# A change to a kernel

A Trainium2 kernel in raw Bass. Each change is traced through the code before it is run; then its result is given, and at the end why.

## The inputs

From the reference program:

~~~python
D_MODEL = 1024
BATCH = 1
SEQ = 1024
DEPTH = 1
EPS = 1e-6
MEM_LEN = 256
SSM_WIDTH = D_MODEL // 2
SSM_GROUP = 16
SSM_GROUPS = SSM_WIDTH // SSM_GROUP
SSM_STATE = 64
SGU_WIDTH = D_MODEL // 2
SGU_HEADS = 4
SGU_HEAD_DIM = SGU_WIDTH // SGU_HEADS
CHUNK = 128
XA_HEADS = 4
XA_HEAD_DIM = 128
XA_WIDTH = XA_HEADS * XA_HEAD_DIM
N_BRANCHES = 3
BRANCH_WIDTH = 512
IN_COLS = SSM_WIDTH + 2 * SGU_WIDTH + XA_WIDTH
N_GROUPS = 8
EXPERTS_PER_GROUP = 8
N_EXPERTS = N_GROUPS * EXPERTS_PER_GROUP
TOP_K = 2
D_FF_EXPERT = D_MODEL // 2
MOE_BLOCK = 128
kernel_name = "hybrid_s5_gmlp_memxattn_hmoe"
~~~

The reference program's inputs, by name, type and shape:

~~~text
x: float32 [1, 1024, 1024]
mem: float32 [1, 256, 1024]
g_mix: float32 [1, 1024]
g_mem: float32 [1, 1024]
w_in: float32 [1, 1024, 2048]
w_gate: float32 [1, 1024, 3072]
b_gate: float32 [1, 3072]
lam_re: float32 [1, 32, 64]
lam_im: float32 [1, 32, 64]
log_dt: float32 [1, 32]
b_re: float32 [1, 32, 64, 16]
b_im: float32 [1, 32, 64, 16]
c_re: float32 [1, 32, 16, 64]
c_im: float32 [1, 32, 16, 64]
d_skip: float32 [1, 512]
w_glu: float32 [1, 512, 1024]
b_glu: float32 [1, 1024]
g_sgu: float32 [1, 512]
w_spatial: float32 [1, 4, 128, 128]
b_spatial: float32 [1, 4, 128]
w_kv: float32 [1, 1024, 1024]
w_branch: float32 [1, 3, 512, 1024]
w_out: float32 [1, 1024, 1024]
g_ffn: float32 [1, 1024]
w_group: float32 [1, 1024, 8]
b_group: float32 [1, 8]
w_router: float32 [1, 1024, 64]
b_router: float32 [1, 64]
w1: float32 [1, 64, 1024, 512]
w3: float32 [1, 64, 1024, 512]
w2: float32 [1, 64, 512, 1024]
g_final: float32 [1024]
~~~

## The kernel

This version passes the check below. Parts that the changes do not touch are left out, as marked.

~~~python
from contextlib import ExitStack
import math
import concourse.bass as bass
from concourse import mybir
F32 = mybir.dt.float32
I32 = mybir.dt.int32
U32 = mybir.dt.uint32
ALU = mybir.AluOpType
ACT = mybir.ActivationFunctionType
AX = mybir.AxisListType
P = 128
D = 1024
KD = D // P
T = 1024
NT = T // P
HALF = 512
MEM = 256
NM = MEM // P
W = 512
KW = W // P
HEADS = 4
G = 32
GH = 16
NP_ = 64
PAIRS = G // 2
STEP = 8
CH = T // STEP
QUADS = 4
QP = PAIRS // QUADS
NG, PER = 8, 8
E = NG * PER
FF = 512
CAP = 32
QUARTERS = P // CAP
SLOTS = 4
TURNS = E // SLOTS
COLS = T // CAP
PICKS = 4
UNITS = E + 2 * T // CAP
SLOT_UNITS = TURNS + 2 * T // CAP
FIRST = 1000
ROUTES = E + NG
EPS = 1e-6
N_SSM, N_BIAS = 18, 6
UP_INC = 16 * 2
ANG, SIN, COS = 14, 30, 32
ROUND = 1.5 * 2 ** 23
TURN_MID = 0.0019350051879882812
TURN_LOW = 2 * math.pi - 6.28125 - TURN_MID
QK_SCALE = 128 ** -0.5
def bc(ap, axis, n):
    x = ap.unsqueeze(axis)
    shape = list(x.shape)
    shape[axis] = n
    return x.broadcast_to(shape)
class Steps:
    def __init__(self, eng, sem):
        self.eng, self.sem, self.base, self.n = eng, sem, 0, 0
    def __call__(self, ins):
        ins.then_inc(self.sem, 1)
        self.n += 1
        self.eng.wait_ge(self.sem, self.base + self.n)
    def enter(self, i, per):
        self.kept = self.base + self.n
        self.base, self.n = self.kept + i * per, 0
    def leave(self, turns, per):
        assert self.n == per, (self.n, per)
        self.base, self.n = self.kept + turns * per, 0
def program(nc, x, mem, g_mix, g_mem, w_in, w_gate, b_gate, lam_re, lam_im, log_dt, b_re, b_im,
            c_re, c_im, d_skip, w_glu, b_glu, g_sgu, w_spatial, b_spatial, w_kv, w_branch, w_out,
            g_ffn, w_group, b_group, w_router, b_router, w1, w3, w2, g_final, out):
    ctx = ExitStack()
    with ctx:
        def sb(name, shape, dt=F32):
            return ctx.enter_context(nc.sbuf_tensor(name, shape, dt))
        def sem(name):
            return ctx.enter_context(nc.semaphore(name))
        act_bank = [ctx.enter_context(nc.psum_tensor(f"act_bank{i}", [P, 512], F32)) for i in range(4)]
        dve_bank = [ctx.enter_context(nc.psum_tensor(f"dve_bank{i}", [P, 512], F32)) for i in range(4)]
# ... lines 80 to 102 left out
        var = sb("var", [P, 8])
        rstd = sb("rstd", [P, 8])
        consts = sb("consts", [P, 2])
        soft = sb("soft", [P, 2, 3, HEADS])
        token_id = sb("token_id", [P, NT], I32)
        no_token = sb("no_token", [CAP, 1], I32)
        table_row = sb("table_row", [P, 2, NT], I32)
        y_row = sb("y_row", [P, 2, NT], I32)
        choice_w = sb("choice_w", [P, 2, NT])
        spans = sb("spans", [1, 3, SLOTS * TURNS], I32)
        tokens = sb("tokens", [CAP, SLOTS, COLS], I32)
        gather_idx = sb("gather_idx", [CAP, 1], I32)
        nT = norm_store[:, :].rearrange("p (k t) -> p k t", k=KD)
        nT_phase = norm_store[:, :].rearrange("p (k c s) -> p k s c", k=KD, s=STEP)
        h_late = norm_store[:, :].rearrange("p (i d) -> p i d", i=NT)
        x_rows = mid_store[:, :].rearrange("p (i d) -> p i d", i=NT)
        XC = mid_store[:, 0:4096].rearrange("c (g n) -> c g n", g=G)
        XC_phase = mid_store[:, 0:4096].rearrange("c (g s h) -> c s g h", g=G, s=STEP)
        YC_phase = mid_store[:, 4096:8192].rearrange("c (s w) -> c s w", s=STEP)
        YC = mid_store[:, 4096:8192].rearrange("c (s g j h) -> c g j s h", s=STEP, j=PAIRS, g=2)
        CO = [unit[n][:, 0:PAIRS * 9 * GH].rearrange("p (j t h) -> p j t h", j=PAIRS, t=9) for n in (4, 9)]
# ... lines 124 to 138 left out
        KT = unit[10][0:GH, :].rearrange("h (g t) -> h g t", g=G)
        prep_tmp = unit[10][:, :]
        UT = [unit[10][:, 1024 * s:1024 * (s + 1)].rearrange("p (g c) -> p g c", g=2 * QP) for s in range(2)]
# ... lines 142 to 146 left out
        def tiles(n, k):
            return unit[n][:, :].rearrange("p (k n) -> p k n", k=k)
# ... lines 149 to 171 left out
        ones = unit[9][:, 3776:3904]
# ... lines 173 to 177 left out
        n_units, ends, first_unit, all_ends = (late[:, 144 + E * n:144 + E * (n + 1)] for n in range(4))
# ... lines 179 to 194 left out
        FQ, DQ = FF // QUARTERS, D // QUARTERS
        xg = gain_b[0:CAP, :]
        xT = gain_a[:, 0:256].rearrange("p (k t) -> p k t", k=KD)
        silu_g = gain_a[:, 256:384]
        hid = gain_a[:, 384:512]
        hidT = gain_a[:, 512:640].rearrange("p (j t) -> p j t", j=QUARTERS)
        y_rows = [lane_row[:, 0:DQ], lane_row[:, DQ:2 * DQ], now[:, 0:DQ], now[:, DQ:2 * DQ]]
        y_bank = [act_bank[1], act_bank[2], act_bank[3], dve_bank[2]]
# ... lines 203 to 206 left out
        xf_dram = nc.dram_tensor("xf_rows", [T, D], F32, kind="Internal").ap()
        h_dram = nc.dram_tensor("h_rows", [T, D], F32, kind="Internal").ap()
        table_dram = nc.dram_tensor("expert_token_table", [E * T, 1], I32, kind="Internal").ap()
        table_of = table_dram.rearrange("(e p n) a -> e p (n a)", e=E, p=CAP)
        y_dram = nc.dram_tensor("unit_results", [UNITS * CAP, D], F32, kind="Internal").ap()
# ... lines 212 to 239 left out
        merged, xf_made, xf_stored = sem("merged"), sem("xf_made"), [sem(f"xf_stored{s}") for s in range(2)]
        table_cleared, routed, table_filled = sem("table_cleared"), sem("routed"), sem("table_filled")
        table_blank, tile_routed, rows_picked, weighted = (
            sem("table_blank"), sem("tile_routed"), sem("rows_picked"), sem("weighted"))
        tokens_loaded = [sem(f"tokens_loaded{s}") for s in range(SLOTS)]
        group_max, group_sum, hot_made = sem("group_max"), sem("group_sum"), sem("hot_made")
        tokens_cleared = sem("tokens_cleared")
        up_loaded = [sem(f"up_loaded{s}") for s in range(SLOTS)]
        down_loaded = [sem(f"down_loaded{s}") for s in range(SLOTS)]
        per_slot = {n: [sem(f"{n}{s}") for s in range(SLOTS)] for n in
                    ("gu_ready", "silu_ready", "hid_ready",
                     "hid_turned", "hidT_ready", "y_ready", "y_drained", "y_stored")}
        picked = [sem(f"picked{b}") for b in range(PICKS)]
        pick_used, out_root, out_rstd, out_scaled = (
            sem("pick_used"), sem("out_root"), sem("out_rstd"), sem("out_scaled"))
        out_made = [sem(f"out_made{z}") for z in range(2)]
        out_stored = [sem(f"out_stored{b}") for b in range(PICKS)]
        act_jobs, dve_jobs = {}, {}
        def plan(jobs, name, n):
            jobs[name] = sum(c for _, c in jobs.values()), n
        for family, rows in (
# ... lines 261 to 269 left out
        def job(jobs, name, i=0):
            return jobs[name][0] + i
        def jobs_end(jobs, name):
            return jobs[name][0] + jobs[name][1]
        def out_job(i):
            return job(dve_jobs, "out", 2 * i if i < 2 else 4 * i - 3)
        def logits_job(i):
            return job(dve_jobs, "out", 4 * i + 4 if i < NT - 1 else 4 * i + 2)
        def rank_job(i):
            return job(dve_jobs, "out", 4 * i + 7 if i < NT - 2 else 29 + 2 * (i - NT + 2))
        last_of = range(E - SLOTS, E)
        def each_unit(eng, body, enter=None):
            with eng.Fori(0, TURNS) as t:
                for s in range(SLOTS):
                    at = bass.ds(t * SLOTS + s, 1)
                    first = eng.value_load(spans[0:1, 0, at], min_val=0, max_val=SLOT_UNITS)
                    end = eng.value_load(spans[0:1, 1, at], min_val=0, max_val=SLOT_UNITS)
                    shift = eng.value_load(spans[0:1, 2, at], min_val=0, max_val=UNITS)
                    if enter:
                        enter(s, t)
                    with eng.Fori(first, end) as c:
                        u = nc.s_assert_within(c + shift, 0, UNITS - 1, skip_runtime_bounds_check_because=(
                            "the units of all experts are at most UNITS"))
                        body(c, s, u, t, first)
        block = ctx.enter_context(nc.Block())
        @block.sync
        def _(sp):
            x_tiles = x[0].rearrange("(i p) d -> i p d", p=P)
            for i in range(NT):
                sp.dma_start(x_rows[:, i], x_tiles[i]).then_inc(x_row_loaded[i], 16)
            def columns(w, a, n):
                return w[:, a:a + n].rearrange("(k p) n -> p k n", p=P)
            sp.dma_start(w_ssm, columns(w_in[0], 0, W)).then_inc(w_loaded["ssm"], 16)
            for n, v in enumerate((lam_re, lam_im)):
# ... lines 304 to 350 left out
            def gate_weights(m, s):
                for i in range(3):
                    sp.dma_start(w_gate_s[s][:, :, i], m(gate_cols)[i]).then_inc(gate_loaded[s], 16)
            def branch_weights(m, s):
                for i in range(3):
                    sp.dma_start(w_br_s[s][:, i], m(branch_cols)[i]).then_inc(gate_loaded[s], 16)
# ... lines 357 to 368 left out
                    def tile_m(a):
                        return a[bass.ds(2 * t + s, 1)].rearrange("m i p k c -> (m i) p k c")
# ... lines 371 to 376 left out
            def expert_up(w_up, s, halves=(0, 1)):
                for z in halves:
                    sp.dma_start(w13[s][:, z].rearrange("p k n -> p (k n)"),
                                 w_up[z].rearrange("e (p k) n -> p (e k n)", p=P)).then_inc(up_loaded[s], 16)
            def expert_down(w_down, s):
                sp.dma_start(w2s[s], w_down.rearrange("e (k p) n -> p (e k) n", p=P)).then_inc(down_loaded[s], 16)
            def expert(at):
                return (w1[0][at], w3[0][at]), w2[0][at]
            sp.wait_ge(merged, 2 * KD)
# ... lines 386 to 393 left out
            for e in range(2):
                up, down = expert(bass.ds(e, 1))
                expert_up(up, e)
                expert_down(down, e)
# ... lines 398 to 405 left out
            sp.wait_ge(dve_filled, out_job(NT - 1) + 2)
            up, down = expert(bass.ds(2, 1))
            expert_up(up, 2)
            expert_down(down, 2)
            up, down = expert(bass.ds(3, 1))
            expert_up(up, 3, halves=(0,))
            for s in range(2):
                sp.wait_ge(h_stored[s], 16 * (NT // 2))
                sp.wait_ge(xf_stored[s], 16 * (NT // 2))
            sp.wait_ge(act_filled, jobs_end(act_jobs, "xfT"))
            expert_down(down, 3)
            sp.wait_ge(rows_picked, 1)
            expert_up(up, 3, halves=(1,))
            def refill(e, s):
                first = sp.value_load(spans[0:1, 0, bass.ds(e, 1)], min_val=0, max_val=SLOT_UNITS)
                up, down = expert(bass.ds(e, 1))
                sp.wait_ge(per_slot["gu_ready"][s], first)
                sp.dma_start(tokens[:, s], table_of[bass.ds(e, 1)].rearrange("e p n -> (e p) n")
                             ).then_inc(tokens_loaded[s], 16)
                expert_up(up, s)
                sp.wait_ge(per_slot["y_ready"][s], first)
                expert_down(down, s)
            with sp.Fori(1, TURNS) as t:
                for s in range(SLOTS):
                    refill(t * SLOTS + s, s)
            last = sp.value_load(spans[0:1, 1, E - SLOTS:E - SLOTS + 1], min_val=0, max_val=SLOT_UNITS)
            sp.wait_ge(per_slot["gu_ready"][0], last)
            for i in range(NT):
                sp.dma_start(h_late[:, i], h_dram[i * P:(i + 1) * P]).then_inc(h_loaded[i], 16)
            sp.wait_ge(per_slot["y_ready"][0], last)
            sp.dma_start(final_gain, bc(g_final, 0, P)).then_inc(gain_loaded["final"], 16)
            for i in range(NT):
                b = i % PICKS
                sp.wait_ge(out_made[i % 2], i // 2 + 1)
                sp.dma_start(out[0].rearrange("(i p) d -> i p d", p=P)[i], mix_out[b]).then_inc(out_stored[b], 16)
            for b in range(PICKS):
                sp.wait_ge(out_stored[b], 16 * NT // PICKS)
        @block.gpsimd
        def _(pool):
# ... lines 445 to 453 left out
            for z in range(2):
                rows = (E + z * (UNITS - E) // 2) * CAP
                for n in range(2):
                    a = rows + n * 4 * P
                    pool.dma_start(y_dram[a:a + 4 * P].rearrange("(p b) d -> p (b d)", p=P), unit[6][:, :]
                                   ).then_inc(results_cleared, 16)
            nc.gpsimd.iota(token_id[:, :], [[P, NT]], base=0, channel_multiplier=1).then_inc(masks_made, 1)
            blank = now.bitcast(I32)
            nc.gpsimd.memset(no_token[:, :], T).then_inc(masks_made, 1)
            nc.gpsimd.memset(blank, T).then_inc(table_blank, 1)
            pool.wait_ge(table_blank, 1)
            pool.dma_start(table_dram.rearrange("(p n) a -> p (n a)", p=P), blank).then_inc(table_cleared, 16)
            def complex_mul(o, x, y, tmp):
                for dst, a, b, op in ((tmp[0], x[0], y[0], ALU.mult), (tmp[1], x[1], y[1], ALU.mult),
                                      (tmp[2], x[0], y[1], ALU.mult), (tmp[3], x[1], y[0], ALU.mult),
                                      (o[0], tmp[0], tmp[1], ALU.subtract), (o[1], tmp[2], tmp[3], ALU.add)):
                    step(nc.gpsimd.tensor_tensor(dst, a, b, op))
# ... lines 471 to 473 left out
            def double_phases(have):
                for a in range(0, have, 32):
                    n = min(32, have - a)
                    complex_mul([phase[r][:, :, have + a:have + a + n] for r in range(2)],
                                [phase[r][:, :, have - 1:have].broadcast_to([P, PAIRS, n]) for r in range(2)],
                                [phase[r][:, :, a:a + n] for r in range(2)],
                                [b[:, 0:PAIRS * n].rearrange("p (j c) -> p j c", j=PAIRS) for b in phase_tmp])
# ... lines 481 to 508 left out
            with pool.Fori(0, KD // 2) as t:
                for s in range(2):
                    pool.wait_ge(act_drained, t * 12 + (job(act_jobs, "gates", 6 * s + 6) - 12))
                    nc.gpsimd.tensor_copy(gate_bias_now[:, s], gate_bias[:, :, bass.ds(2 * t + s, 1)].rearrange(
                        "p i m -> p (i m)")).then_inc(gate_bias_picked, 1)
            pool.wait_ge(dve_filled, jobs_end(dve_jobs, "branches"))
            step(nc.gpsimd.memset(ones, 1.0))
            nc.gpsimd.affine_select(out=lower, in_=ones, compare_op=ALU.is_gt, fill=0.0, base=0,
                                    pattern=[[1, P]], channel_multiplier=-1).then_inc(masks_made, 1)
            nc.gpsimd.iota(rev, [[-1, E]], base=FIRST, channel_multiplier=0,
# ... lines 519 to 522 left out
            for i in range(NT):
                pool.wait_ge(tile_routed, i + 1)
                for c in range(2):
                    pool.indirect_dma_start(
                        table_dram, bass.IndirectOffsetOnAxis(ap=table_row[:, c, i:i + 1], axis=0),
                        token_id[:, i:i + 1], None).then_inc(table_filled, 16)
            pool.wait_ge(tokens_cleared, 1)
            pool.wait_ge(routed, 1)
            def gather(idx, u):
                pool.wait_ge(tok_turned, u + 1)
                pool.nop(nofuse=True)
                nc.gpsimd.tensor_copy(gather_idx[:, :], idx).then_inc(idx_copied, 1)
                pool.wait_ge(idx_copied, u + 1)
                pool.nop(nofuse=True)
                pool.indirect_dma_start(xg, None, xf_dram,
                                        bass.IndirectOffsetOnAxis(ap=gather_idx[:, 0:1], axis=0),
                                        bounds_check=T - 1, oob_is_err=False).then_inc(tok_gathered, 16)
            def unit_work(c, s, u, t, first):
                column = nc.s_assert_within(c - first, 0, COLS - 1, skip_runtime_bounds_check_because=(
                    "an expert has at most T tokens"))
                gather(tokens[:, s, bass.ds(column, 1)], u)
            def expert_tokens(s, t):
                pool.wait_ge(tokens_loaded[s], (t + 1) * 16)
                pool.nop(nofuse=True)
            each_unit(pool, unit_work, expert_tokens)
            units = (pool.value_load(spans[0:1, 1, E - 1:E], min_val=0, max_val=SLOT_UNITS)
                     + pool.value_load(spans[0:1, 2, E - 1:E], min_val=0, max_val=UNITS))
            gather(no_token[:, :], units)
            last = [pool.value_load(spans[0:1, 1, e:e + 1], min_val=0, max_val=SLOT_UNITS) for e in last_of]
            for s in range(SLOTS):
                pool.wait_ge(per_slot["y_stored"][s], last[s] * (16 * QUARTERS) + 16 * QUARTERS)
            pool.nop(nofuse=True)
            def pick(i):
                b = i % PICKS
                if i >= PICKS:
                    pool.wait_ge(pick_used, i - PICKS + 1)
                for c in range(2):
                    pool.indirect_dma_start(y_pick[b][c], None, y_dram,
                                            bass.IndirectOffsetOnAxis(ap=y_row[:, c, i:i + 1], axis=0)
                                            ).then_inc(picked[b], 16)
            for i in range(PICKS):
# ... lines 564 to 573 left out
        def _(pe):
            def act_bank_for(n):
                if n >= 4:
                    pe.wait_ge(act_drained, n - 3)
                return act_bank[n % 4]
            def dve_bank_for(n):
                if n >= 4:
                    pe.wait_ge(dve_drained, n - 3)
                return dve_bank[n % 4]
            def accumulate(out_, pairs, first=True):
                for n, (stationary, moving) in enumerate(pairs):
                    ins = nc.tensor.matmul(out_, stationary, moving, start=first and n == 0,
                                           stop=n == len(pairs) - 1)
                return ins
            def turn(bank, blocks, rows=P):
                for n, block_ in enumerate(blocks):
                    ins = nc.tensor.transpose(bank[:, n * rows:(n + 1) * rows], block_, ident[0:rows, 0:rows])
                return ins
            pe.wait_ge(consts_made, 3)
            for i in range(NT):
                pe.wait_ge(row_normed[i % 2], i // 2 + 1)
                bank = act_bank_for(job(act_jobs, "x", i))
                turn(bank, [x_rows[:, i, k * P:(k + 1) * P] for k in range(4)]).then_inc(act_filled, 1)
                bank = dve_bank_for(job(dve_jobs, "x", i))
                turn(bank, [x_rows[:, i, k * P:(k + 1) * P] for k in range(4, 8)]).then_inc(dve_filled, 1)
            pe.wait_ge(act_drained, NT)
            pe.wait_ge(dve_drained, NT)
# ... lines 601 to 606 left out
            bank = dve_bank_for(job(dve_jobs, "c"))
            turn(bank, [c_raw[:, n] for n in range(4)]).then_inc(dve_filled, 1)
            pe.wait_ge(tables_made, 1)
            for q in range(QUADS):
# ... lines 611 to 624 left out
            for q in range(QUADS):
                for n in range(2):
                    bank = act_bank_for(job(act_jobs, "chunk_in", 2 * q + n))
                    turn(bank, [XC[:, PAIRS * n + QP * q + j] for j in range(QP)]).then_inc(act_filled, 1)
                pe.wait_ge(act_drained, job(act_jobs, "chunk_in", 2 * q + 1) + 1)
                for r in range(2):
# ... lines 631 to 670 left out
            for i in range(NM):
                pe.wait_ge(row_normed[i], NT // 2 + 1)
                bank = act_bank_for(job(act_jobs, "mem", i))
                turn(bank, [rows_norm[i][:, k * P:(k + 1) * P] for k in range(4)]).then_inc(act_filled, 1)
                bank = dve_bank_for(job(dve_jobs, "mem", i))
                turn(bank, [rows_norm[i][:, k * P:(k + 1) * P] for k in range(4, 8)]).then_inc(dve_filled, 1)
            pe.wait_ge(act_drained, jobs_end(act_jobs, "mem"))
            pe.wait_ge(dve_drained, jobs_end(dve_jobs, "mem"))
# ... lines 679 to 697 left out
            def scores(i):
                for n in range(2):
                    bank = act_bank_for(job(act_jobs, "scores", 2 * i + n))
                    for h in range(2):
                        ins = nc.tensor.matmul(bank[:, h * MEM:(h + 1) * MEM], qT[:, 2 * n + h, i * P:(i + 1) * P],
                                               kT[:, 2 * n + h], start=True, stop=True)
                    ins.then_inc(act_filled, 1)
# ... lines 705 to 721 left out
            bank = dve_bank_for(job(dve_jobs, "wT"))
            turn(bank, [spatial_raw[:, h] for h in range(HEADS)]).then_inc(dve_filled, 1)
            pe.wait_ge(w_loaded["v"], 16)
            for i in range(NT):
# ... lines 726 to 763 left out
            def project(i):
                for z in range(2):
                    bank = dve_bank_for(out_job(i) + z)
                    ins = accumulate(bank[:, :], [(mergedT[:, k, i * P:(i + 1) * P],
                                                   w_out_s[k // 4][:, k % 4, z * HALF:(z + 1) * HALF]) for k in range(KD)])
                    ins.then_inc(dve_filled, 1)
            def rank(i):
                pe.wait_ge(hot_made, 2 * i + 2)
                pe.wait_ge(masks_made, 4)
                bank = dve_bank_for(rank_job(i))
                for c in range(2):
                    nc.tensor.matmul(bank[:, 0:E], lower, hot[:, i, c], start=c == 0, stop=False)
                ins = nc.tensor.matmul(bank[:, 0:E], ones, chosen, start=False, stop=True)
                if i == NT - 1:
                    for c in range(2):
                        nc.tensor.matmul(bank[:, E:2 * E], ones, hot[:, i, c], start=c == 0, stop=False)
                    ins = nc.tensor.matmul(bank[:, E:2 * E], ones, chosen, start=False, stop=True)
                ins.then_inc(dve_filled, 1)
            project(0)
            for i in range(NT):
# ... lines 784 to 788 left out
                for n in range(2):
                    bank = act_bank_for(job(act_jobs, "xfT", 2 * i + n))
                    ins = turn(bank, [rows_norm[i % 2][:, k * P:(k + 1) * P] for k in range(4 * n, 4 * n + 4)])
                    ins.then_inc(act_filled, 1)
                pe.wait_ge(act_drained, job(act_jobs, "xfT", 2 * i + 2))
                bank = dve_bank_for(logits_job(i))
                ins = accumulate(bank[:, 0:ROUTES], [(xfT[i % 2][:, k], w_route[:, k]) for k in range(KD)])
                ins.then_inc(dve_filled, 1)
            rank(NT - 1)
            pe.wait_ge(dve_drained, jobs_end(dve_jobs, "out"))
            pe.wait_ge(routed, 1)
            pe.sem_inc(tok_turned, 1)
            def turn_tokens(u):
                pe.wait_ge(tok_gathered, (u + 1) * 16)
                pe.nop(nofuse=True)
                turn(dve_bank[0], [xg[:, k * P:(k + 1) * P] for k in range(KD)], CAP).then_inc(tok_turned, 1)
            def work(c, s, u, t, first):
                pe.wait_ge(xT_ready, u + 1)
                pe.wait_ge(up_loaded[s], (t + 1) * UP_INC)
                for k in range(KD):
                    for h in range(QUARTERS):
                        ins = nc.tensor.matmul(
                            act_bank[0][h * CAP:(h + 1) * CAP, 0:2 * FQ].rearrange("t (w n) -> t w n", w=2), xT[:, k],
                            w13[s][:, :, k, h * FQ:(h + 1) * FQ], start=k == 0, stop=k == KD - 1)
                ins.then_inc(per_slot["gu_ready"][s], 1)
                turn_tokens(u + 1)
                pe.wait_ge(per_slot["hid_ready"][s], c + 1)
                turn(dve_bank[1], [hid]).then_inc(per_slot["hid_turned"][s], 1)
                pe.wait_ge(per_slot["hidT_ready"][s], c + 1)
                pe.wait_ge(down_loaded[s], (t + 1) * 16)
                pe.wait_ge(per_slot["y_drained"][s], c + 1)
                for j in range(QUARTERS):
                    for z in range(QUARTERS):
                        ins = nc.tensor.matmul(y_bank[s][z * CAP:(z + 1) * CAP, 0:DQ], hidT[:, j],
                                               w2s[s][:, j, z * DQ:(z + 1) * DQ], start=j == 0, stop=j == QUARTERS - 1)
                ins.then_inc(per_slot["y_ready"][s], 1)
            turn_tokens(0)
            each_unit(pe, work)
        @block.scalar
        def _(act):
            step = Steps(act, act_step)
            act.dma_start(gain_a[:, :], bc(g_mix[0], 0, P)).then_inc(gains_loaded, 16)
            act.wait_ge(consts_made, 3)
            def drained(ins):
                ins.then_inc(act_drained, 1)
            def mean_root(src, dump, s, width=D):
                step(nc.scalar.activation(dump, src, ACT.Square, scale=width ** -0.5,
                                          accum_out=meansq[:, s:s + 1]))
                nc.scalar.activation(root[:, s:s + 1], meansq[:, s:s + 1], ACT.Sqrt, bias=consts[:, 0:1]
                                     ).then_inc(root_made[s], 1)
            def drain(name, i, dst, func=ACT.Copy, width=512, shape=None, bias=None):
                n = job(act_jobs, name, i)
                act.wait_ge(act_filled, n + 1)
                src = act_bank[n % 4][:, 0:width]
                if shape:
                    src = src.rearrange(shape[0], **shape[1])
                kw = {"bias": bias} if bias is not None else {}
                ins = nc.scalar.activation(dst, src, func, **kw)
                drained(ins)
                return ins
            for q in range(2):
                tiles_ = range(4 * q, 4 * q + 4)
# ... lines 851 to 854 left out
                at = slice(4 * q, 4 * q + 4)
                nc.scalar.activation(root[:, at], meansq[:, at], ACT.Sqrt, bias=consts[:, 0:1]).then_inc(x_root, 1)
            for i in range(NT):
                drain("x", i, nT[:, 0:4, i * P:(i + 1) * P], shape=("p (k t) -> p k t", dict(k=4)))
# ... lines 859 to 922 left out
            with act.Fori(0, KD // 2) as t:
                for n in range(12):
# ... lines 925 to 928 left out
                    if n % 6 == 0:
                        act.wait_ge(gate_bias_picked, t * 2 + (s + 1))
                    drained(nc.scalar.activation(gates[n % 4], act_bank[g % 4][:, :], ACT.Sigmoid,
                                                 bias=gate_bias_now[:, s, i:i + 1]))
            act.wait_ge(merged, 2 * KD)
# ... lines 934 to 945 left out
                        act.wait_ge(dve_filled, logits_job(i - 2) + 1)
                    drain("xfT", 2 * i + n, xfT[s][:, 4 * n:4 * n + 4], shape=("p (k t) -> p k t", dict(k=4)))
            act.wait_ge(group_max, 1)
            nc.scalar.activation(exp_out, exp_in, ACT.Exp).then_inc(group_sum, 1)
            act.wait_ge(table_filled, 16 * 2 * NT)
            for s in range(SLOTS):
                act.dma_start(tokens[:, s], table_of[s]).then_inc(tokens_loaded[s], 16)
            act.wait_ge(routed, 1)
            act.wait_ge(weighted, 1)
            for s in range(SLOTS):
                act.sem_inc(per_slot["y_drained"][s], 1)
                act.sem_inc(per_slot["y_stored"][s], 16 * QUARTERS)
            def unit_work(c, s, u, t, first):
                act.wait_ge(per_slot["gu_ready"][s], c + 1)
                nc.scalar.activation(silu_g, act_bank[0][:, 0:FQ], ACT.Silu).then_inc(per_slot["silu_ready"][s], 1)
                act.wait_ge(per_slot["y_ready"][s], c + 1)
                act.wait_ge(per_slot["y_stored"][s], c * (16 * QUARTERS) + 16 * QUARTERS)
                nc.scalar.activation(y_rows[s], y_bank[s][:, 0:DQ], ACT.Copy).then_inc(per_slot["y_drained"][s], 1)
                act.wait_ge(per_slot["y_drained"][s], c + 2)
                for z in range(QUARTERS):
                    act.dma_start(y_dram[bass.ds(u * CAP, CAP), z * DQ:(z + 1) * DQ],
                                  y_rows[s][z * CAP:(z + 1) * CAP]).then_inc(per_slot["y_stored"][s], 16)
            each_unit(act, unit_work)
            def scale(i):
                b = i % PICKS
                act.wait_ge(out_rstd, i // 2 + 1)
                if i >= PICKS:
                    act.wait_ge(out_stored[b], 16 * (i // PICKS))
                nc.scalar.activation(mix_out[b], h_late[:, i], ACT.Copy, scale=rstd[:, i:i + 1]).then_inc(out_scaled, 1)
            for i in range(NT):
                act.wait_ge(pick_used, i + 1)
                step(nc.scalar.activation(square_out, h_late[:, i], ACT.Square, scale=D ** -0.5,
# ... lines 978 to 984 left out
        def _(dve):
            v = nc.vector
            step = Steps(dve, dve_step)
            def inverse_root(a, b):
                at = slice(a, b)
                step(v.tensor_scalar(var[:, at], meansq[:, at], EPS, None, ALU.add))
                step(v.reciprocal(rstd[:, at], root[:, at]))
                step(v.tensor_tensor(var[:, at], var[:, at], rstd[:, at], ALU.mult))
                step(v.tensor_tensor(var[:, at], var[:, at], rstd[:, at], ALU.mult))
                step(v.tensor_scalar(var[:, at], var[:, at], -0.5, 1.5, ALU.mult, ALU.add))
                step(v.tensor_tensor(rstd[:, at], rstd[:, at], var[:, at], ALU.mult))
            def norm(dst, src, s, gain):
                return v.scalar_tensor_tensor(out=dst, in0=src, scalar=rstd[:, s:s + 1], in1=gain,
                                              op0=ALU.mult, op1=ALU.mult)
            dve.wait_ge(gains_loaded, 16)
            def drain(name, i, emit):
                n = job(dve_jobs, name, i)
                dve.wait_ge(dve_filled, n + 1)
                return emit(dve_bank[n % 4]).then_inc(dve_drained, 1)
            for q in range(2):
                dve.wait_ge(x_root, q + 1)
# ... lines 1006 to 1011 left out
            def L(n, m=1):
                return lam_v[:, n] if m == 1 else lam_v[:, n:n + m]
            def tt(o, a, b, op):
                step(v.tensor_tensor(o, a, b, op))
            def ts(o, a, s1, op0, s2=None, op1=None):
                step(v.tensor_scalar(o, a, s1, s2, op0, op1) if op1 is not None else v.tensor_scalar(o, a, s1, None, op0))
            def mac(o, a, s, b, op0=ALU.mult, op1=ALU.add):
                step(v.scalar_tensor_tensor(out=o, in0=a, scalar=s, in1=b, op0=op0, op1=op1))
# ... lines 1020 to 1072 left out
            def complex_mul(o, a, b, tmp, conj_a=False):
                tt(tmp[0], a[0], b[0], ALU.mult)
                tt(tmp[1], a[1], b[1], ALU.mult)
                tt(tmp[2], a[0], b[1], ALU.mult)
                tt(tmp[3], a[1], b[0], ALU.mult)
                tt(o[0], tmp[0], tmp[1], ALU.add if conj_a else ALU.subtract)
                tt(o[1], tmp[2], tmp[3], ALU.subtract if conj_a else ALU.add)
            def lane_tmp(n, shape):
                size = math.prod(shape[1:])
                names = "abcd"[:len(shape) - 1]
                flat = prep_tmp[:, n * 1024:n * 1024 + size]
                return flat.rearrange(f"p ({' '.join(names)}) -> p {' '.join(names)}",
                                      **{k: s for k, s in zip(names, shape[1:])})
# ... lines 1086 to 1188 left out
            def maxima(i):
                b = i % 2
                for n in range(2):
                    k = job(act_jobs, "scores", 2 * i + n)
                    dve.wait_ge(act_filled, k + 1)
                    step(v.tensor_reduce(soft[:, b, 2, 2 * n:2 * n + 2],
                                         act_bank[k % 4][:, :].rearrange("p (h m) -> p h m", h=2), AX.X, ALU.max))
                v.tensor_scalar(soft[:, b, 0], soft[:, b, 2], -QK_SCALE, None, ALU.mult).then_inc(max_made, 1)
                dve.wait_ge(max_made, i + 1)
            maxima(0)
# ... lines 1199 to 1247 left out
            def residual(i):
                s = i % 2
                dve.wait_ge(x_loaded[s], 16 * (2 + i // 2))
                for z in range(2):
                    n = out_job(i) + z
                    dve.wait_ge(dve_filled, n + 1)
                    cols = slice(z * HALF, (z + 1) * HALF)
                    v.tensor_tensor(rows_in[s][:, cols], dve_bank[n % 4][:, :], rows_in[s][:, cols], ALU.add
                                    ).then_inc(dve_drained, 1)
# ... lines 1257 to 1277 left out
            def choose(i):
# ... lines 1279 to 1284 left out
                for c in range(2):
                    step(v.tensor_reduce(top[:, c:c + 1], masked, AX.X, ALU.max))
                    mac(trial, masked, top[:, c:c + 1], rev, ALU.is_ge, ALU.mult)
                    step(v.tensor_reduce(mark[:, c:c + 1], trial, AX.X, ALU.max))
                    v.tensor_scalar(hot[:, i, c], rev, mark[:, c:c + 1], None, ALU.is_equal).then_inc(hot_made, 1)
                    dve.wait_ge(hot_made, 2 * i + c + 1)
                    if c == 0:
# ... lines 1292 to 1298 left out
            for i in range(NT):
# ... lines 1300 to 1309 left out
                dve.wait_ge(dve_filled, n + 1)
                v.tensor_tensor(lg, dve_bank[n % 4][:, 0:ROUTES], route_bias[:, :], ALU.add).then_inc(dve_drained, 1)
                dve.wait_ge(dve_drained, n + 1)
                choose(i)
            v.tensor_copy(route_mark[:, :], exp_in[:, 71:72]).then_inc(group_max, 1)
            place(NT - 1)
            n = rank_job(NT - 1)
            v.tensor_scalar(n_units, dve_bank[n % 4][:, E:2 * E], CAP / 2 - 0.5, 1.0 / CAP, ALU.add, ALU.mult
                            ).then_inc(dve_drained, 1)
            dve.wait_ge(dve_drained, n + 1)
            ts(n_units, n_units, ROUND, ALU.add)
            ts(n_units, n_units, ROUND, ALU.subtract, 1.0, ALU.max)
            for s in range(SLOTS):
                step(v.tensor_tensor_scan(ends[:, s:E:SLOTS], ones[:, 0:TURNS], n_units[:, s:E:SLOTS], 0.0,
                                          ALU.mult, ALU.add))
            tt(first_unit, ends, n_units, ALU.subtract)
            step(v.tensor_tensor_scan(all_ends, ones[:, 0:E], n_units, 0.0, ALU.mult, ALU.add))
            step(v.tensor_copy(spans[0:1, 0], first_unit[0:1, :]))
            step(v.tensor_copy(spans[0:1, 1], ends[0:1, :]))
            v.tensor_tensor(spans[0:1, 2], all_ends[0:1, :], ends[0:1, :], ALU.subtract).then_inc(routed, 1)
            dve.wait_ge(routed, 1)
            tt(all_ends, all_ends, n_units, ALU.subtract)
            tt(pick_rows, hot, bc(bc(all_ends, 1, 2), 1, NT), ALU.mult)
            step(v.tensor_reduce(base, pick_rows, AX.X, ALU.add))
            mac(row_of, base, float(CAP), pos)
            v.tensor_copy(y_row[:, :, :], row_of.rearrange("p i c -> p c i")).then_inc(rows_picked, 1)
            dve.wait_ge(group_sum, 1)
            ratio = exp_out[:, 64:72]
            step(v.tensor_reduce(gsum, exp_out[:, 0:64].rearrange("p (i g) -> p i g", i=NT), AX.X, ALU.add))
            mac(den, ratio, 1.0, gsum, ALU.add, ALU.mult)
            step(v.reciprocal(choice_w[:, 0], den))
            v.tensor_tensor(choice_w[:, 1], choice_w[:, 0], ratio, ALU.mult).then_inc(weighted, 1)
            dve.wait_ge(weighted, 1)
            def take_tokens(u):
                dve.wait_ge(tok_turned, u + 2)
                v.tensor_copy(xT, dve_bank[0][:, 0:KD * CAP].rearrange("p (k t) -> p k t", k=KD)
                              ).then_inc(xT_ready, 1)
            def unit_work(c, s, u, t, first):
                dve.wait_ge(per_slot["silu_ready"][s], c + 1)
                v.tensor_tensor(hid, silu_g, act_bank[0][:, FQ:2 * FQ], ALU.mult).then_inc(per_slot["hid_ready"][s], 1)
                dve.wait_ge(per_slot["hid_turned"][s], c + 1)
                v.tensor_copy(hidT, dve_bank[1][:, 0:P].rearrange("p (j t) -> p j t", j=QUARTERS)
                              ).then_inc(per_slot["hidT_ready"][s], 1)
                take_tokens(u + 1)
            take_tokens(0)
            each_unit(dve, unit_work)
            def finish(i):
                b = i % PICKS
                dve.wait_ge(out_root, i + 1)
                inverse_root(i, i + 1)
                if i % 2:
                    v.tensor_copy(route_mark[:, :], rstd[:, i:i + 1]).then_inc(out_rstd, 1)
                    return
                if i >= PICKS:
                    dve.wait_ge(out_stored[b], 16 * (i // PICKS))
                norm(mix_out[b], h_late[:, i], i, final_gain).then_inc(out_made[0], 1)
# ... lines 1366 to 1376 left out
_INS = ["x", "mem", "g_mix", "g_mem", "w_in", "w_gate", "b_gate", "lam_re", "lam_im", "log_dt", "b_re", "b_im",
        "c_re", "c_im", "d_skip", "w_glu", "b_glu", "g_sgu", "w_spatial", "b_spatial", "w_kv", "w_branch",
        "w_out", "g_ffn", "w_group", "b_group", "w_router", "b_router", "w1", "w3", "w2", "g_final"]
def kernel(**inputs):
# ... lines 1381 to 1385 left out
    for name in _INS:
        a = np.ascontiguousarray(inputs[name])
        arrays[f"in_{name}"] = a
        args.append(nc.dram_tensor(f"in_{name}", a.shape, mybir.dt.from_np(a.dtype), kind="ExternalInput").ap())
    args.append(nc.dram_tensor("out_0", (1, T, D), F32, kind="ExternalOutput").ap())
# ... lines 1391 to 1393 left out
~~~

## The check

Each version is built for the chip and then run in the instruction-level simulator with its race detector on. The run must end, and the outputs must be finite and agree with the reference within bounds. A version can fail by a data race, a semaphore race, a deadlock, NaN or inf, wrong values, a read of memory that it has not written, or a refusal by the build. The simulator fills memory that was never written with NaN and refuses most reads of bytes that still belong to an earlier tile.

## Change 1, to the kernel above

~~~diff
--- before.py
+++ after.py
@@ -37,7 +37,6 @@
 COLS = T // CAP
 PICKS = 4
 UNITS = E + 2 * T // CAP
-SLOT_UNITS = TURNS + 2 * T // CAP
 FIRST = 1000
 ROUTES = E + NG
 EPS = 1e-6
@@ -109,7 +108,8 @@
         table_row = sb("table_row", [P, 2, NT], I32)
         y_row = sb("y_row", [P, 2, NT], I32)
         choice_w = sb("choice_w", [P, 2, NT])
-        spans = sb("spans", [1, 3, SLOTS * TURNS], I32)
+        starts = sb("starts", [1, E + 1], I32)
+        slot_shift = sb("slot_shift", [1, E], I32)
         tokens = sb("tokens", [CAP, SLOTS, COLS], I32)
         gather_idx = sb("gather_idx", [CAP, 1], I32)
         nT = norm_store[:, :].rearrange("p (k t) -> p k t", k=KD)
@@ -247,8 +247,9 @@
         up_loaded = [sem(f"up_loaded{s}") for s in range(SLOTS)]
         down_loaded = [sem(f"down_loaded{s}") for s in range(SLOTS)]
         per_slot = {n: [sem(f"{n}{s}") for s in range(SLOTS)] for n in
-                    ("gu_ready", "silu_ready", "hid_ready",
-                     "hid_turned", "hidT_ready", "y_ready", "y_drained", "y_stored")}
+                    ("y_stored",)}
+        gu_ready, silu_ready, hid_ready, hid_turned, hidT_ready, y_ready, y_drained = (
+            sem(n) for n in ("gu_ready", "silu_ready", "hid_ready", "hid_turned", "hidT_ready", "y_ready", "y_drained"))
         picked = [sem(f"picked{b}") for b in range(PICKS)]
         pick_used, out_root, out_rstd, out_scaled = (
             sem("pick_used"), sem("out_root"), sem("out_rstd"), sem("out_scaled"))
@@ -277,20 +278,18 @@
             return job(dve_jobs, "out", 4 * i + 4 if i < NT - 1 else 4 * i + 2)
         def rank_job(i):
             return job(dve_jobs, "out", 4 * i + 7 if i < NT - 2 else 29 + 2 * (i - NT + 2))
-        last_of = range(E - SLOTS, E)
+        def start_of(eng, e):
+            return eng.value_load(starts[0:1, bass.ds(e, 1)], min_val=0, max_val=UNITS)
         def each_unit(eng, body, enter=None):
             with eng.Fori(0, TURNS) as t:
+                end = start_of(eng, t * SLOTS)
                 for s in range(SLOTS):
-                    at = bass.ds(t * SLOTS + s, 1)
-                    first = eng.value_load(spans[0:1, 0, at], min_val=0, max_val=SLOT_UNITS)
-                    end = eng.value_load(spans[0:1, 1, at], min_val=0, max_val=SLOT_UNITS)
-                    shift = eng.value_load(spans[0:1, 2, at], min_val=0, max_val=UNITS)
-                    if enter:
-                        enter(s, t)
+                    first, end = end, start_of(eng, t * SLOTS + (s + 1))
+                    kept = enter(s, t) if enter else None
                     with eng.Fori(first, end) as c:
-                        u = nc.s_assert_within(c + shift, 0, UNITS - 1, skip_runtime_bounds_check_because=(
+                        u = nc.s_assert_within(c, 0, UNITS - 1, skip_runtime_bounds_check_because=(
                             "the units of all experts are at most UNITS"))
-                        body(c, s, u, t, first)
+                        body(u, s, t, first, kept)
         block = ctx.enter_context(nc.Block())
         @block.sync
         def _(sp):
@@ -417,22 +416,22 @@
             sp.wait_ge(rows_picked, 1)
             expert_up(up, 3, halves=(1,))
             def refill(e, s):
-                first = sp.value_load(spans[0:1, 0, bass.ds(e, 1)], min_val=0, max_val=SLOT_UNITS)
+                past = start_of(sp, e - (SLOTS - 1))
                 up, down = expert(bass.ds(e, 1))
-                sp.wait_ge(per_slot["gu_ready"][s], first)
+                sp.wait_ge(gu_ready, past)
                 sp.dma_start(tokens[:, s], table_of[bass.ds(e, 1)].rearrange("e p n -> (e p) n")
                              ).then_inc(tokens_loaded[s], 16)
                 expert_up(up, s)
-                sp.wait_ge(per_slot["y_ready"][s], first)
+                sp.wait_ge(y_ready, past)
                 expert_down(down, s)
             with sp.Fori(1, TURNS) as t:
                 for s in range(SLOTS):
                     refill(t * SLOTS + s, s)
-            last = sp.value_load(spans[0:1, 1, E - SLOTS:E - SLOTS + 1], min_val=0, max_val=SLOT_UNITS)
-            sp.wait_ge(per_slot["gu_ready"][0], last)
+            past = start_of(sp, E - SLOTS + 1)
+            sp.wait_ge(gu_ready, past)
             for i in range(NT):
                 sp.dma_start(h_late[:, i], h_dram[i * P:(i + 1) * P]).then_inc(h_loaded[i], 16)
-            sp.wait_ge(per_slot["y_ready"][0], last)
+            sp.wait_ge(y_ready, past)
             sp.dma_start(final_gain, bc(g_final, 0, P)).then_inc(gain_loaded["final"], 16)
             for i in range(NT):
                 b = i % PICKS
@@ -537,20 +536,19 @@
                 pool.indirect_dma_start(xg, None, xf_dram,
                                         bass.IndirectOffsetOnAxis(ap=gather_idx[:, 0:1], axis=0),
                                         bounds_check=T - 1, oob_is_err=False).then_inc(tok_gathered, 16)
-            def unit_work(c, s, u, t, first):
-                column = nc.s_assert_within(c - first, 0, COLS - 1, skip_runtime_bounds_check_because=(
+            def unit_work(u, s, t, first, kept):
+                column = nc.s_assert_within(u - first, 0, COLS - 1, skip_runtime_bounds_check_because=(
                     "an expert has at most T tokens"))
                 gather(tokens[:, s, bass.ds(column, 1)], u)
             def expert_tokens(s, t):
                 pool.wait_ge(tokens_loaded[s], (t + 1) * 16)
                 pool.nop(nofuse=True)
             each_unit(pool, unit_work, expert_tokens)
-            units = (pool.value_load(spans[0:1, 1, E - 1:E], min_val=0, max_val=SLOT_UNITS)
-                     + pool.value_load(spans[0:1, 2, E - 1:E], min_val=0, max_val=UNITS))
-            gather(no_token[:, :], units)
-            last = [pool.value_load(spans[0:1, 1, e:e + 1], min_val=0, max_val=SLOT_UNITS) for e in last_of]
+            gather(no_token[:, :], start_of(pool, E))
             for s in range(SLOTS):
-                pool.wait_ge(per_slot["y_stored"][s], last[s] * (16 * QUARTERS) + 16 * QUARTERS)
+                e = E - SLOTS + s
+                used = start_of(pool, e + 1) - pool.value_load(slot_shift[0:1, e:e + 1], min_val=0, max_val=UNITS)
+                pool.wait_ge(per_slot["y_stored"][s], used * (16 * QUARTERS) + 16 * QUARTERS)
             pool.nop(nofuse=True)
             def pick(i):
                 b = i % PICKS
@@ -802,7 +800,7 @@
                 pe.wait_ge(tok_gathered, (u + 1) * 16)
                 pe.nop(nofuse=True)
                 turn(dve_bank[0], [xg[:, k * P:(k + 1) * P] for k in range(KD)], CAP).then_inc(tok_turned, 1)
-            def work(c, s, u, t, first):
+            def work(u, s, t, first, kept):
                 pe.wait_ge(xT_ready, u + 1)
                 pe.wait_ge(up_loaded[s], (t + 1) * UP_INC)
                 for k in range(KD):
@@ -810,18 +808,18 @@
                         ins = nc.tensor.matmul(
                             act_bank[0][h * CAP:(h + 1) * CAP, 0:2 * FQ].rearrange("t (w n) -> t w n", w=2), xT[:, k],
                             w13[s][:, :, k, h * FQ:(h + 1) * FQ], start=k == 0, stop=k == KD - 1)
-                ins.then_inc(per_slot["gu_ready"][s], 1)
+                ins.then_inc(gu_ready, 1)
                 turn_tokens(u + 1)
-                pe.wait_ge(per_slot["hid_ready"][s], c + 1)
-                turn(dve_bank[1], [hid]).then_inc(per_slot["hid_turned"][s], 1)
-                pe.wait_ge(per_slot["hidT_ready"][s], c + 1)
+                pe.wait_ge(hid_ready, u + 1)
+                turn(dve_bank[1], [hid]).then_inc(hid_turned, 1)
+                pe.wait_ge(hidT_ready, u + 1)
                 pe.wait_ge(down_loaded[s], (t + 1) * 16)
-                pe.wait_ge(per_slot["y_drained"][s], c + 1)
+                pe.wait_ge(y_drained, u + 1)
                 for j in range(QUARTERS):
                     for z in range(QUARTERS):
                         ins = nc.tensor.matmul(y_bank[s][z * CAP:(z + 1) * CAP, 0:DQ], hidT[:, j],
                                                w2s[s][:, j, z * DQ:(z + 1) * DQ], start=j == 0, stop=j == QUARTERS - 1)
-                ins.then_inc(per_slot["y_ready"][s], 1)
+                ins.then_inc(y_ready, 1)
             turn_tokens(0)
             each_unit(pe, work)
         @block.scalar
@@ -952,20 +950,22 @@
                 act.dma_start(tokens[:, s], table_of[s]).then_inc(tokens_loaded[s], 16)
             act.wait_ge(routed, 1)
             act.wait_ge(weighted, 1)
+            act.sem_inc(y_drained, 1)
             for s in range(SLOTS):
-                act.sem_inc(per_slot["y_drained"][s], 1)
                 act.sem_inc(per_slot["y_stored"][s], 16 * QUARTERS)
-            def unit_work(c, s, u, t, first):
-                act.wait_ge(per_slot["gu_ready"][s], c + 1)
-                nc.scalar.activation(silu_g, act_bank[0][:, 0:FQ], ACT.Silu).then_inc(per_slot["silu_ready"][s], 1)
-                act.wait_ge(per_slot["y_ready"][s], c + 1)
-                act.wait_ge(per_slot["y_stored"][s], c * (16 * QUARTERS) + 16 * QUARTERS)
-                nc.scalar.activation(y_rows[s], y_bank[s][:, 0:DQ], ACT.Copy).then_inc(per_slot["y_drained"][s], 1)
-                act.wait_ge(per_slot["y_drained"][s], c + 2)
+            def unit_work(u, s, t, first, shift):
+                act.wait_ge(gu_ready, u + 1)
+                nc.scalar.activation(silu_g, act_bank[0][:, 0:FQ], ACT.Silu).then_inc(silu_ready, 1)
+                act.wait_ge(y_ready, u + 1)
+                act.wait_ge(per_slot["y_stored"][s], (u - shift) * (16 * QUARTERS) + 16 * QUARTERS)
+                nc.scalar.activation(y_rows[s], y_bank[s][:, 0:DQ], ACT.Copy).then_inc(y_drained, 1)
+                act.wait_ge(y_drained, u + 2)
                 for z in range(QUARTERS):
                     act.dma_start(y_dram[bass.ds(u * CAP, CAP), z * DQ:(z + 1) * DQ],
                                   y_rows[s][z * CAP:(z + 1) * CAP]).then_inc(per_slot["y_stored"][s], 16)
-            each_unit(act, unit_work)
+            def expert_shift(s, t):
+                return act.value_load(slot_shift[0:1, bass.ds(t * SLOTS + s, 1)], min_val=0, max_val=UNITS)
+            each_unit(act, unit_work, expert_shift)
             def scale(i):
                 b = i % PICKS
                 act.wait_ge(out_rstd, i // 2 + 1)
@@ -1320,13 +1320,12 @@
             ts(n_units, n_units, ROUND, ALU.add)
             ts(n_units, n_units, ROUND, ALU.subtract, 1.0, ALU.max)
             for s in range(SLOTS):
-                step(v.tensor_tensor_scan(ends[:, s:E:SLOTS], ones[:, 0:TURNS], n_units[:, s:E:SLOTS], 0.0,
+                step(v.tensor_tensor_scan(ends[0:1, s:E:SLOTS], ones[0:1, 0:TURNS], n_units[0:1, s:E:SLOTS], 0.0,
                                           ALU.mult, ALU.add))
-            tt(first_unit, ends, n_units, ALU.subtract)
             step(v.tensor_tensor_scan(all_ends, ones[:, 0:E], n_units, 0.0, ALU.mult, ALU.add))
-            step(v.tensor_copy(spans[0:1, 0], first_unit[0:1, :]))
-            step(v.tensor_copy(spans[0:1, 1], ends[0:1, :]))
-            v.tensor_tensor(spans[0:1, 2], all_ends[0:1, :], ends[0:1, :], ALU.subtract).then_inc(routed, 1)
+            step(v.memset(starts[:, 0:1], 0))
+            step(v.tensor_copy(starts[0:1, 1:E + 1], all_ends[0:1, :]))
+            v.tensor_tensor(slot_shift[0:1, :], all_ends[0:1, :], ends[0:1, :], ALU.subtract).then_inc(routed, 1)
             dve.wait_ge(routed, 1)
             tt(all_ends, all_ends, n_units, ALU.subtract)
             tt(pick_rows, hot, bc(bc(all_ends, 1, 2), 1, NT), ALU.mult)
@@ -1344,12 +1343,12 @@
                 dve.wait_ge(tok_turned, u + 2)
                 v.tensor_copy(xT, dve_bank[0][:, 0:KD * CAP].rearrange("p (k t) -> p k t", k=KD)
                               ).then_inc(xT_ready, 1)
-            def unit_work(c, s, u, t, first):
-                dve.wait_ge(per_slot["silu_ready"][s], c + 1)
-                v.tensor_tensor(hid, silu_g, act_bank[0][:, FQ:2 * FQ], ALU.mult).then_inc(per_slot["hid_ready"][s], 1)
-                dve.wait_ge(per_slot["hid_turned"][s], c + 1)
+            def unit_work(u, s, t, first, kept):
+                dve.wait_ge(silu_ready, u + 1)
+                v.tensor_tensor(hid, silu_g, act_bank[0][:, FQ:2 * FQ], ALU.mult).then_inc(hid_ready, 1)
+                dve.wait_ge(hid_turned, u + 1)
                 v.tensor_copy(hidT, dve_bank[1][:, 0:P].rearrange("p (j t) -> p j t", j=QUARTERS)
-                              ).then_inc(per_slot["hidT_ready"][s], 1)
+                              ).then_inc(hidT_ready, 1)
                 take_tokens(u + 1)
             take_tokens(0)
             each_unit(dve, unit_work)
~~~

### Trace

1. Hunks in order.
- `SLOT_UNITS` goes; `spans` [1,3,64] I32 becomes `starts` [1,65] and `slot_shift` [1,64].
- Seven per-slot semaphore lists become single semaphores; of the `per_slot` lists only `y_stored` stays per slot.
- `last_of` goes; `start_of` arrives; `each_unit` loops `c` over global unit numbers and passes `kept`.
- SP: `refill` and the tail wait on `gu_ready` and `y_ready` with `starts` values.
- Pool: `u - first` for the column, `start_of(pool, E)` for the last gather, `used` for the final store waits.
- PE, ACT, DVE: waits at `u + 1`; ACT fetches `slot_shift` through `expert_shift`.
- DVE: the scan into `ends` runs on partition 0 only, `first_unit` is no longer computed, and `starts` and `slot_shift` are written.

2. Are the numbers right? Take n_units = 2, 1, 3, 1, 1 for experts 0 to 4. `all_ends` is 2, 3, 6, 7, 8. `starts[0]` is 0 from the memset and `starts[1:65]` is the copy, so `starts` is 0, 2, 3, 6, 7, 8. In turn 0, slot 0 runs [0,2), slot 1 [2,3), slot 2 [3,6), slot 3 [6,7). Turn 1 begins with `start_of(eng, t * SLOTS)` = starts[4] = 7 and slot 0 runs [7,8). These are the values that the old `c + shift` gave. The last turn, t = 15, s = 3, reads index 60 + 4 = 64, inside 65 columns. `n_units` is at least 1 through `1.0, ALU.max`, and the total stays within UNITS = 64 + 64 = 128.

3. Who writes the new tensors before their first read? `step(v.memset(starts[:, 0:1], 0))` and the stepped copy cover columns 0 and 1 to 64, and `slot_shift` is written whole by the instruction that increments `routed`. PE, Pool and ACT each have `wait_ge(routed, 1)` before `each_unit`; DVE has `dve.wait_ge(routed, 1)`. SP passes `sp.wait_ge(rows_picked, 1)`, and that increment comes after DVE has waited on `routed`. All five readers are ordered after the writes. The Trainium skill's VectorE page warns that the drain does not protect a same-engine read-after-write; here each producer is stepped, so the copy of `all_ends` and the subtraction from `ends` follow completed scans.

4. Does the narrower scan leave rows of `ends` unwritten that something reads? The printed readers of `ends` are the last subtraction, `ends[0:1, :]`, and nothing else, since the `first_unit` line is gone. `all_ends` is still scanned over all partitions, as `pick_rows` needs. The operands `ends[0:1, s:E:SLOTS]`, `ones[0:1, 0:TURNS]` and `n_units[0:1, s:E:SLOTS]` all have 16 elements and start at partition 0, one quadrant. Closed by the `[0:1]` in the reader.

5. Does refill overwrite a slot still in use? For e = 4, s = 0: `past = start_of(sp, e - (SLOTS - 1))` = starts[1] = 2. `gu_ready` reaches 2 after both gate matmuls of expert 0, so `w13[0]` is free. Those matmuls followed `xT_ready`, hence the gathers and the index copies, so `tokens[:, 0]` is free. For e = 63: starts[60] = all_ends[59], expert 59 being the slot's previous user. `y_ready` at the same number frees `w2s[s]`. The tail reads starts[61] = all_ends[60], the end of the last expert of slot 0. The smallest index is 1 and the largest here 61.

6. Can a global count be met early by a different slot's unit? Each of `gu_ready`, `hid_turned` and `y_ready` is incremented only by PE, in loop order; the skill's TensorE page says matmuls start and complete in program order. `silu_ready` comes from ACT and `hid_ready` and `hidT_ready` from DVE, one each per unit, with the next unit gated by PE's progress. So value u + 1 means unit u and all before it.

7. `y_drained` has two kinds of increment: `act.sem_inc(y_drained, 1)` and the copy. For u = 0, PE waits for 1, met by the sequencer increment alone, because the copy needs `y_ready` ≥ 1, which follows that PE wait. After copy 0 the value is 2; PE for u = 1 waits for 2. Middle unit u = 40: PE waits for 41, which means copy 39 is done. ACT's own `wait_ge(y_drained, u + 2)` after copy u sees exactly u + 2. No ambiguity.

8. Does the stricter `y_drained` wait deadlock? PE at u needs copy u-1. ACT's copy u-1 needs `y_ready` ≥ u, already posted by PE at u-1, and earlier stores of its slot, which DMA finishes alone. ACT then needs `gu_ready` ≥ u + 1, posted by PE before its `hid_ready` wait. DVE's `hid_turned` and `take_tokens(u + 1)` waits are met by PE's turns; `turn_tokens(u + 1)` needs the gather of u + 1, gated by `tok_turned` u + 2 in Pool's `gather`, which PE posts at turn u + 1?

9. That count needs correction: `pe.sem_inc(tok_turned, 1)` gives 1, and turn j makes j + 2. Gather u + 1 waits for u + 2, which is turn u, done earlier. If expert e + 4 awaits SP, that refill needs work of expert e and earlier, and the gather of expert e + 1's first unit, whose tokens were loaded before. No cycle. The last gather, index starts[64] = all units, feeds PE's final `turn_tokens(u + 1)`.

10. Are `y_rows` safe? For expert 4 above, `ends[4]` = 2 + 1 = 3 and `slot_shift[4]` = 8 - 3 = 5. Unit 7 gives `u - shift` = 2, so the wait is 2 × 64 + 64 = 192: the seed 64 plus two stored units of slot 0. Exact. The final Pool wait uses `starts[e+1] - slot_shift[e]` = `ends[e]`, the slot's whole count, so picks follow every store. The Pool column `u - first` is 7 - 7 = 0.

11. Do banks or shared scratch lose an ordering? `y_bank[s]` now waits for every earlier drain, which includes the slot's own. `silu_g` and `hid` are reused only after PE's next gate matmul, which sits behind `hidT_ready`. `act_bank[0]` is rewritten after the same wait; DVE's `hid` read precedes it.

12. Is anything refused? Space shrinks: 768 bytes of `spans` become 260 + 256. Semaphores shrink by 32 - 11 = 21. Offsets are 4-byte aligned for I32. One open point is the static range of `used * 64 + 64` and `(u - shift) * 64 + 64`, whose bounds admit negatives and about 8256; runtime values equal the old `c * 64 + 64`. The Trainium skill does not say how a builder judges such a range. `place` is left out; its outputs are consumed through unchanged lines.

13. Weighing: no fault was met. The riskiest new access is ACT's overwrite of `y_rows[s]` under the recomputed slot count, closed by `(u - shift) * (16 * QUARTERS) + 16 * QUARTERS`. The forecast is that the run ends with correct values, the remaining doubt being the range of the register expressions in the waits.

Verdict before the run: it passes the check (chance of passing: 88 in 100).

### Result

The version was refused by the build.

~~~text
negative_wait: it waits on a semaphore against a negative constant, or a register that may be negative, for which a chip waits for ever: leave such a wait out: ['Activation_tmp_3903', 'Activation_tmp_3974', 'Activation_tmp_4045', 'Activation_tmp_4116', 'Pool_tmp_1017', 'Pool_tmp_1042', 'Pool_tmp_1067', 'Pool_tmp_992']
loaded_wait: it waits on a semaphore against a value that is loaded from memory and that nothing bounds; a chip waits for ever on a negative one: load it with value_load(min_val=, max_val=), which asserts them, or wait against max(value, 0): ['Activation_tmp_3903', 'Activation_tmp_3974', 'Activation_tmp_4045', 'Activation_tmp_4116', 'Pool_tmp_1017', 'Pool_tmp_1042', 'Pool_tmp_1067', 'Pool_tmp_992']
~~~

## Trying a fix

Step 12 left this open. The four Activation registers are likely `(u - shift) * 64 + 64`, and the four Pool ones `used * 64 + 64`, one per slot. Bounded loads do not bound their difference below. A repair must count by addition: bounded slot ends drive ACT's loop and Pool's waits.

~~~diff
--- before.py
+++ after.py
@@ -38,4 +38,5 @@
 PICKS = 4
 UNITS = E + 2 * T // CAP
+SLOT_UNITS = TURNS + 2 * T // CAP
 FIRST = 1000
 ROUTES = E + NG
@@ -111,4 +112,5 @@
         starts = sb("starts", [1, E + 1], I32)
         slot_shift = sb("slot_shift", [1, E], I32)
+        slot_ends = sb("slot_ends", [1, E + SLOTS], I32)
         tokens = sb("tokens", [CAP, SLOTS, COLS], I32)
         gather_idx = sb("gather_idx", [CAP, 1], I32)
@@ -547,6 +549,5 @@
             gather(no_token[:, :], start_of(pool, E))
             for s in range(SLOTS):
-                e = E - SLOTS + s
-                used = start_of(pool, e + 1) - pool.value_load(slot_shift[0:1, e:e + 1], min_val=0, max_val=UNITS)
+                used = pool.value_load(slot_ends[0:1, E + s:E + s + 1], min_val=0, max_val=SLOT_UNITS)
                 pool.wait_ge(per_slot["y_stored"][s], used * (16 * QUARTERS) + 16 * QUARTERS)
             pool.nop(nofuse=True)
@@ -954,9 +955,9 @@
             for s in range(SLOTS):
                 act.sem_inc(per_slot["y_stored"][s], 16 * QUARTERS)
-            def unit_work(u, s, t, first, shift):
+            def unit_work(c, s, u):
                 act.wait_ge(gu_ready, u + 1)
                 nc.scalar.activation(silu_g, act_bank[0][:, 0:FQ], ACT.Silu).then_inc(silu_ready, 1)
                 act.wait_ge(y_ready, u + 1)
-                act.wait_ge(per_slot["y_stored"][s], (u - shift) * (16 * QUARTERS) + 16 * QUARTERS)
+                act.wait_ge(per_slot["y_stored"][s], c * (16 * QUARTERS) + 16 * QUARTERS)
                 nc.scalar.activation(y_rows[s], y_bank[s][:, 0:DQ], ACT.Copy).then_inc(y_drained, 1)
                 act.wait_ge(y_drained, u + 2)
@@ -964,7 +965,15 @@
                     act.dma_start(y_dram[bass.ds(u * CAP, CAP), z * DQ:(z + 1) * DQ],
                                   y_rows[s][z * CAP:(z + 1) * CAP]).then_inc(per_slot["y_stored"][s], 16)
-            def expert_shift(s, t):
-                return act.value_load(slot_shift[0:1, bass.ds(t * SLOTS + s, 1)], min_val=0, max_val=UNITS)
-            each_unit(act, unit_work, expert_shift)
+            with act.Fori(0, TURNS) as t:
+                for s in range(SLOTS):
+                    at = bass.ds(t * SLOTS + s, 1)
+                    first = act.value_load(slot_ends[0:1, at], min_val=0, max_val=SLOT_UNITS)
+                    end = act.value_load(slot_ends[0:1, bass.ds(t * SLOTS + (s + SLOTS), 1)],
+                                         min_val=0, max_val=SLOT_UNITS)
+                    shift = act.value_load(slot_shift[0:1, at], min_val=0, max_val=UNITS)
+                    with act.Fori(first, end) as c:
+                        u = nc.s_assert_within(c + shift, 0, UNITS - 1, skip_runtime_bounds_check_because=(
+                            "the units of all experts are at most UNITS"))
+                        unit_work(c, s, u)
             def scale(i):
                 b = i % PICKS
@@ -1325,4 +1334,6 @@
             step(v.tensor_tensor_scan(all_ends, ones[:, 0:E], n_units, 0.0, ALU.mult, ALU.add))
             step(v.memset(starts[:, 0:1], 0))
+            step(v.memset(slot_ends[:, 0:SLOTS], 0))
+            step(v.tensor_copy(slot_ends[0:1, SLOTS:SLOTS + E], ends[0:1, :]))
             step(v.tensor_copy(starts[0:1, 1:E + 1], all_ends[0:1, :]))
             v.tensor_tensor(slot_shift[0:1, :], all_ends[0:1, :], ends[0:1, :], ALU.subtract).then_inc(routed, 1)
~~~

Every store wait now takes a loop count that starts at a bounded load, or a bounded load itself, times 64 plus 64. Four zeros followed by `ends` give `first` and `end` for each expert, with top index 67 of 68. Both writes precede `routed`. The new tensor takes 272 bytes, so the three take 788 against 768 for `spans`; a full memory, or a fault hidden behind the refusal, is the remaining risk. Chance of passing: 86 in 100.

The patched version passed the check.

The run confirms that bounded slot ends cure the fault for the check; the patched version was not run on a chip. The store waits take the same values at run time as in change 1; what differs is that they no longer subtract one bounded value from another, so what is multiplied by 64 now has a lower bound of zero. ACT gives up its loop over `starts`; the shared counts stay. "Bounded loads do not bound their difference below" is false: the bound is -128, which is below zero. "A repair must count by addition" is too strong: the message also allows `max(value, 0)`. The printed code shows no other place to mend.

## Why change 1 failed

The rule is the build's own, given in its message and not by a skill page: a wait may not use a register that may be negative, nor a loaded value that nothing bounds. With operands in 0 to 128, each difference can fall to -128, and times 64 plus 64 that is -8128. Before the change, `c` and `last[s]` came from `value_load` with `min_val=0`, so these waits could not fall below 64.

On a chip. The build refuses this version, so no program exists and nothing reaches a chip.

The trace in hindsight. Step 12 went wrong. It set down that the bounds of `used * 64 + 64` and `(u - shift) * 64 + 64` "admit negatives", and left that as an open point, setting against it that "runtime values equal the old `c * 64 + 64`". True runtime values do not settle a check made on the range a register may take. Step 13 carries the error on: its "no fault was met" and its forecast of a pass are wrong, although it does name the range of these expressions as the remaining doubt.

The printed code pointed the other way. In its printed expert loops the passing kernel waits on sums and constant multiples of bounded terms, and `u` was formed as `c + shift`, with no wait value recovered by subtraction. The one difference of two registers printed there, `c - first`, is wrapped in `s_assert_within` and feeds an index, not a wait.

Step 10 is right on its numbers (192 for expert 4) but calls them "Exact" without asking what range the builder holds for them. Step 8 ends on a wrong turn number, which step 9 corrects.

To carry over. When a semaphore wait takes a computed value, compute the lowest value that the bounds of its terms allow; a subtraction is where it most easily falls below zero. If it is below zero, or rests on a loaded value that nothing bounds, this build refuses the wait, even where the data never makes it negative. Terms with a lower bound of zero that are only added, or `max(value, 0)`, meet the rule.
